# A change to a kernel

A Trainium2 kernel in raw Bass. Each change is traced through the code before it is run; then its result is given, and at the end why.

## The inputs

From the reference program:

~~~python
D_MODEL = 1024
BATCH = 1
SEQ = 256
DEPTH = 2
MLA_HEADS = 8
MLA_Q_RANK = 256
MLA_KV_RANK = 128
MLA_NOPE = 64
MLA_ROPE = 32
MLA_V = 64
ROPE_THETA = 10000.0
GDN_HEADS = 4
GDN_DK = 128
GDN_DV = 128
GDN_CONV = 4
GDN_CHUNK = 64
FOX_HEADS = 8
FOX_DH = 64
FOX_FORGET_BIAS_MEAN = 2.0
N_BRANCH = 3
BRANCH_W = 512
Q_BLOCK = 128
N_EXPERTS = 16
N_GROUPS = 4
TOP_K = 2
GROUP_SCORE_TOPK = 2
D_EXPERT = 512
DN_ALPHA = (2 * DEPTH) ** 0.25
DN_BETA = (8 * DEPTH) ** -0.25
EPS = 1e-6
GDN_QKV = GDN_HEADS * (2 * GDN_DK + GDN_DV)
FOX_QKV = 3 * FOX_HEADS * FOX_DH
IN_SPLITS = (MLA_Q_RANK, MLA_KV_RANK, MLA_ROPE,
             GDN_QKV, GDN_HEADS * GDN_DV, GDN_HEADS, GDN_HEADS,
             FOX_QKV, FOX_HEADS,
             N_BRANCH * D_MODEL)
D_IN = sum(IN_SPLITS)
kernel_name = "hybrid_mla_gdn_fox_grouped_moe_deepnorm"
~~~

The reference program's inputs, by name, type and shape:

~~~text
x: float32 [1, 256, 1024]
positions: int32 [1, 256]
w_in: float32 [2, 1024, 7088]
mla_q_norm: float32 [2, 256]
mla_w_uq: float32 [2, 256, 768]
mla_kv_norm: float32 [2, 128]
mla_w_ukv: float32 [2, 128, 1024]
gdn_conv: float32 [2, 4, 1536]
gdn_a_log: float32 [2, 4]
gdn_dt_bias: float32 [2, 4]
gdn_out_norm: float32 [2, 128]
fox_f_bias: float32 [2, 8]
w_branch: float32 [2, 3, 512, 1024]
w_out: float32 [2, 1024, 1024]
ln1_g: float32 [2, 1024]
ln1_b: float32 [2, 1024]
router_w: float32 [1024, 16]
router_bias: float32 [16]
exp_w_gate: float32 [2, 16, 1024, 512]
exp_w_up: float32 [2, 16, 1024, 512]
exp_w_down: float32 [2, 16, 512, 1024]
ln2_g: float32 [2, 1024]
ln2_b: float32 [2, 1024]
~~~

## The kernel

This version passes the check below. Parts that the changes do not touch are left out, as marked.

~~~python
from contextlib import ExitStack
import concourse.bass as bass
import numpy as np
from concourse import mybir
F32 = mybir.dt.float32
F32R = mybir.dt.float32r
I32 = mybir.dt.int32
ALU = mybir.AluOpType
ACT = mybir.ActivationFunctionType
AX = mybir.AxisListType
P = 128
D, T, L = 1024, 256, 2
TT = T // P
DK = D // P
Q_RANK, KV_RANK, ROPE, NOPE, HV = 256, 128, 32, 64, 64
H = 8
QH = NOPE + ROPE
FXH = 64 + 16
GH, GC = 4, 64
CONV = 4
E, F = 16, 512
CAP = 64
BW, NB = 512, 3
ALPHA = float((2 * L) ** 0.25)
EPS = 1e-6
MLA_SCALE, FOX_SCALE, GDN_SCALE = QH ** -0.5, 64 ** -0.5, 128 ** -0.5
D_IN = 7088
NEG = -1e30
W_COLS = 520
LOADS = [("in", 0, 416), ("in", 416, 512), ("in", 928, 512), ("in", 1440, 512), ("in", 1952, 520),
# ... lines 31 to 34 left out
NSLOT = 3
PRE = len(LOADS)
assert PRE % NSLOT == 0
PAIRS = E // 2
USES = PRE // NSLOT + PAIRS
J_UQ, J_UKV, J_GATE, J_BR, J_OUT = 8, 9, 10, 16, 19
N_FRONT = 8
PIECES = []
for _j in list(range(N_FRONT)) + list(range(J_GATE, J_BR)):
# ... lines 44 to 46 left out
PIECE = {(j, c): i for i, (j, c, n) in enumerate(PIECES)}
def hi_place(i):
    j, c, n = PIECES[i]
    if j < N_FRONT:
        return ("front", c // P) if n == P else ("small", 1)
    return "small", c // P % 2
HI_BEFORE = {}
for _i in range(len(PIECES)):
    HI_BEFORE[_i] = max((k for k in range(_i) if hi_place(k) == hi_place(_i)), default=None)
C_ID, C_TRIBD, C_ONES, C_ONESBD, C_TRI, C_LVL = 0, 128, 256, 384, 512, 640
LEVELS = (1, 2, 4, 8, 16, 32)
C_CAUS = C_LVL + 128 * len(LEVELS)
C_ROT = C_CAUS + 384
C_SLOT = C_ROT + 128
C_MISC = C_SLOT + CAP
C_END = C_MISC + 32
PR = 2 + 1 + 1 + CONV * 12
R_QN, R_KVN, R_ON, R_CONV = 0, 2, 3, 4
# ... lines 65 to 98 left out
PT_LAG = 3
# ... lines 100 to 135 left out
MIX = interleaved()
FRONT = [f"xa{i}" for i in range(4)] + ["cq", "ckv"] + [f"gp{i}" for i in range(6)] + ["gz0", "gz1", "abT"] + \
    ["fq0", "gab", "fq1", "fk0", "fk1", "crms", "fv0", "fv1", "fT"] + [f"mq{i}" for i in range(4)] + ["ff"] + \
    [f"mr{i}" for i in range(4)] + ["mkr"] + [f"mk{i}" for i in range(4)] + ["mv0", "mv1", "fF"]
BACK = [f"br{n}_{j}" for n in range(NB) for j in range(4)] + [f"wo{h}_{t}" for t in range(TT) for h in range(2)] + \
    [f"xb{i}" for i in range(4)] + ["rt", "rp"]
NBANK = 8
FIXED = {"XG0": 0, "XG1": 1, "XT0": 0, "XT1": 1, "Y0": 4, "Y1": 5, "Y2": 6, "Y3": 7}
BANK_ORDER = FRONT + MIX + BACK
BANK, BEFORE = {}, [0] * NBANK
for _i, _name in enumerate(BANK_ORDER + list(FIXED)):
    _b = FIXED.get(_name, _i % NBANK)
    BANK[_name] = (_b, BEFORE[_b])
    BEFORE[_b] += 1
PAIR = {"GU0": (2, 0), "HG0": (3, 0), "DN0": (3, 1), "GU1": (2, 1), "XG0": (0, 0), "XG1": (1, 0), "HG1": (3, 2),
        "XT0": (0, 1), "XT1": (1, 1), "DN1": (3, 3)}
PER_PAIR = [2, 2, 2, 4]
AFTER = [BEFORE[b] + PAIRS * (PER_PAIR[b] if b < 4 else 0) for b in range(NBANK)]
DENSE = {"G0": (0, 0), "U0": (1, 0), "G1": (2, 0), "U1": (3, 0), "HT0": (4, 0), "HT1": (5, 0),
         "D0_0": (6, 0), "D0_1": (7, 0), "D1_0": (6, 1), "D1_1": (7, 1)}
PER_DENSE = [1, 1, 1, 1, 1, 1, 2, 2]
EVENTS = """xh_ready hi_made lo_made hi_used rows_ready pad_zero conv_ready silu_ready crstd_ready cn_ready small_neg small_ln gexp_ready small_ready
# ... lines 158 to 161 left out
def build(nc, x, positions, w_in, w_uq, w_ukv, w_branch, w_out, w_gate, w_up, w_down, router_w,
          param_rows, row_params, ln_params, consts, out):
    ctx = ExitStack()
    with ctx:
        def sb(name, shape, dt=F32):
            return ctx.enter_context(nc.sbuf_tensor(name, shape, dt))
        def sem(name):
            return ctx.enter_context(nc.semaphore(name))
        with nc.sbuf_tensor("W", [P, NSLOT, DK * W_COLS], F32) as W, nc.sbuf_tensor("xT", [P, DK, T], F32) as xT, \
                nc.sbuf_tensor("gate_lo", [P, 16, T], F32) as gate_lo:
# ... lines 172 to 176 left out
        x_tok = sb("x_tok", [P, TT, D])
# ... lines 178 to 198 left out
        rw = sb("rw", [P, DK, E])
# ... lines 200 to 203 left out
        lnst = sb("lnst", [P, 8])
        over_flag = sb("over_flag", [P, 1], I32)
        carved = [0]
        def carve(a, b):
            lo = carved[0]
            carved[0] += a * b
            return gdn_mem[:, lo:lo + a * b].rearrange("p (a b) -> p a b", b=b)
# ... lines 211 to 213 left out
        def slot_mem(s, rows, n):
            flat = W[:, s, 0:rows * n] if s < NSLOT else gdn_mem[:, (s - NSLOT) * DK * F:(s - NSLOT) * DK * F + rows * n]
            return flat.rearrange("p (k n) -> p k n", n=n)
# ... lines 217 to 222 left out
        LT, AT = gA[:, 0:8, :], gA[:, 8:16, :]
        RK, WT = gR[:, 0:8, :], gR[:, 8:16, :]
# ... lines 225 to 228 left out
        KD = cv[:, 4:8, :].rearrange("p a (b c) -> p (a b) c", c=P)
        RV = cv[:, 8:12, :].rearrange("p a (b c) -> p (a b) c", c=P)
# ... lines 231 to 237 left out
        merged = mq
        brtmp = mk[:, 0:4, :].rearrange("p (a b) c -> p a (b c)", b=2)
        res = fq[:, :, :].rearrange("p (t a) c -> p t (a c)", t=TT)
        lnp = fk[:, :, :].rearrange("p (t a) c -> p t (a c)", t=TT)
# ... lines 242 to 249 left out
        G = hi_front[:, 7, 256:512].rearrange("p (t c) -> p t c", t=TT)
# ... lines 251 to 268 left out
        def level(n):
            return cst[:, C_LVL + P * n:C_LVL + P * n + P]
        def misc(i, lo=0, hi=P, n=1):
            return cst[lo:hi, C_MISC + i:C_MISC + i + n]
        bank = [ctx.enter_context(nc.psum_tensor(f"bank{i}", [P, 512], F32)) for i in range(NBANK)]
        filled = [sem(f"filled{i}") for i in range(NBANK)]
        drained = [sem(f"drained{i}") for i in range(NBANK)]
        ev = {name: sem(name) for name in EVENTS}
        act_chain, dve_chain = sem("act_chain"), sem("dve_chain")
        w_loaded = [sem(f"w_loaded{i}") for i in range(2 * NSLOT)]
        w_free = [sem(f"w_free{i}") for i in range(2 * NSLOT)]
        gdn_mem_free, gdn_mem_seen = sem("gdn_mem_free"), sem("gdn_mem_seen")
        consts_loaded, x_loaded = sem("consts_loaded"), sem("x_loaded")
        rows_turned, pcols_ready = sem("rows_turned"), sem("pcols_ready")
        rope_chain, rope_in, rope_sin, rope_ready = sem("rope_chain"), sem("rope_in"), sem("rope_sin"), sem("rope_ready")
        dve_start = sem("dve_start")
        load_seen, turn_seen = sem("load_seen"), sem("turn_seen")
        over_known, over_seen = sem("over_known"), sem("over_seen")
        dense_loaded = [sem(f"dense_loaded{i}") for i in range(NSLOT)]
        dense_free = [sem(f"dense_free{i}") for i in range(NSLOT)]
        layer_done, layer_seen, layer_go, stored = sem("layer_done"), sem("layer_seen"), sem("layer_go"), sem("stored")
        def hi_half(i):
            kind, b = hi_place(i)
            n = PIECES[i][2]
            return hi_front[:, :, b * P:b * P + n] if kind == "front" else w_hi[:, b, :, 0:n]
        def piece_of_w(i):
            j, c, n = PIECES[i]
            return slot_mem(j % NSLOT, DK, LOADS[j][2])[:, :, c:c + n]
        def lo_half(i, cols=None):
            j, c, n = PIECES[i]
            return W_lo[:, j % NSLOT, 0:DK * LOADS[j][2]].rearrange("p (k n) -> p k n", k=DK)[:, :, c:c + (cols or n)]
        def claim(pe, name):
            b, k = BANK[name]
            if k:
                pe.wait_ge(drained[b], k)
            return bank[b]
        def full(name):
            return filled[BANK[name][0]]
        def free(name):
            return drained[BANK[name][0]]
        def arrived(eng, name):
            b, k = BANK[name]
            eng.wait_ge(filled[b], k + 1)
            return bank[b]
        def landed(eng, name):
            b, k = BANK[name]
            eng.wait_ge(drained[b], k + 1)
        def gate_tile(c):
            return gate_lo[:, c, :] if c < 16 else gate_hi[:, c - 16, :]
        def claim_p(pe, i, name):
            b, k = PAIR[name]
            pe.wait_ge(drained[b], i * PER_PAIR[b] + (BEFORE[b] + k))
            return bank[b]
        def arrived_p(eng, i, name):
            b, k = PAIR[name]
            eng.wait_ge(filled[b], i * PER_PAIR[b] + (BEFORE[b] + k + 1))
            return bank[b]
        def landed_p(eng, i, name):
            b, k = PAIR[name]
            eng.wait_ge(drained[b], i * PER_PAIR[b] + (BEFORE[b] + k + 1))
        def full_p(name):
            return filled[PAIR[name][0]]
        def free_p(name):
            return drained[PAIR[name][0]]
        def arrived_d(eng, e, name):
            b, k = DENSE[name]
            eng.wait_ge(filled[b], e * PER_DENSE[b] + (AFTER[b] + k + 1))
            return bank[b]
        def landed_d(eng, e, name):
            b, k = DENSE[name]
            eng.wait_ge(drained[b], e * PER_DENSE[b] + (AFTER[b] + k + 1))
        def overflow(eng, l):
            eng.wait_ge(over_known, l + 1)
            eng.sem_inc(over_seen, 1)
            return eng.value_load(over_flag[0:1, 0:1], min_val=0, max_val=1)
        block = ctx.enter_context(nc.Block())
        N_CONST = 5
        @block.sync
        def _(sp):
# ... lines 348 to 355 left out
            with sp.Fori(0, L) as l:
                for j, (kind, c0, n) in enumerate(LOADS):
# ... lines 358 to 367 left out
                        src = w_out[bass.ds(l, 1), :, c0:c0 + n].rearrange("l (k p) n -> p (l k) n", p=P)
                    rows = src.shape[1]
                    dst = W[:, s, 0:rows * n].rearrange("p (k n) -> p k n", n=n)
                    sp.wait_ge(w_free[s], l * USES + (k + 1))
                    sp.dma_start(dst, src).then_inc(w_loaded[s], 16)
                sp.wait_ge(gdn_mem_free, l + 1)
                sp.sem_inc(gdn_mem_seen, 1)
                with sp.Fori(0, PAIRS) as i:
                    for odd in range(2):
                        for m, (wt, n) in enumerate(((w_gate, F), (w_up, F), (w_down, D))):
                            s = m if odd else m + NSLOT
                            src = wt[bass.ds(l * E + i * 2 + odd, 1), :, :].rearrange("e (k p) n -> p (e k) n", p=P)
                            if odd:
                                sp.wait_ge(w_free[s], l * USES + i + (PRE // NSLOT + 1))
                            else:
                                sp.wait_ge(w_free[s], l * PAIRS + i + 1)
                            sp.dma_start(slot_mem(s, src.shape[1], n), src).then_inc(w_loaded[s], 16)
                with sp.If(overflow(sp, l)):
                    with sp.Fori(0, E) as e:
                        for s, (wt, n) in enumerate(((w_gate, F), (w_up, F), (w_down, D))):
                            src = wt[bass.ds(l * E + e, 1), :, :].rearrange("e (k p) n -> p (e k) n", p=P)
                            dst = W[:, s, 0:src.shape[1] * n].rearrange("p (k n) -> p k n", n=n)
                            sp.wait_ge(dense_free[s], e + 1)
                            sp.dma_start(dst, src).then_inc(dense_loaded[s], 16)
                    for s in range(2):
                        sp.wait_ge(dense_free[s], E + 1)
                    sp.sem_inc(ev["dense_done_sp"], 1)
            sp.wait_ge(layer_go, L)
            sp.dma_start(out.rearrange("(t p) d -> p t d", p=P), x_tok[:, :, :]).then_inc(stored, 16)
            sp.wait_ge(stored, 16)
        @block.tensor
        def _(pe):
            def group(o, pairs, release=None):
                for i, (a, b) in enumerate(pairs):
                    mm = pe.matmul(o, a, b, start=i == 0, stop=i == len(pairs) - 1)
                    if i == 0 and release is not None:
                        mm.then_inc(w_free[release], 1)
                return mm
            def turn(o, src, release=None):
                mm = pe.transpose(o, src, ident)
                if release is not None:
                    mm.then_inc(w_free[release], 1)
                return mm
            pe.wait_ge(consts_loaded, 16 * N_CONST)
            pe.transpose(bank[7][:, 0:L * PR], prow[0:L * PR, :], cst[0:L * PR, 0:L * PR]).then_inc(rows_turned, 1)
            pe.wait_ge(x_loaded, 16)
            pe.wait_ge(pcols_ready, 1)
            with pe.Fori(0, L) as l:
                def weights(j, n):
                    s = j % NSLOT
                    pe.wait_ge(w_loaded[s], l * (16 * USES) + 16 * (j // NSLOT + 1))
                    rows = {J_UQ: 2, J_UKV: 1}.get(j, 4 if J_BR <= j < J_OUT else DK)
                    return W[:, s, 0:rows * n].rearrange("p (k n) -> p k n", n=n)
                def turn_x(kind, first):
                    for i in range(4):
                        t, k0 = i // 2, 4 * (i % 2)
                        o = claim(pe, f"{kind}{i}")
                        if kind == "xb":
                            pe.wait_ge(ev["x_normed_b" if i % 2 else "x_normed_a"], t + 1)
                        for k in range(k0, k0 + 4):
                            mm = turn(o[:, (k - k0) * P:(k - k0 + 1) * P], x_tok[:, t, k * P:(k + 1) * P],
                                      first if i == 0 and k == 0 else None)
                        mm.then_inc(full(f"{kind}{i}"), 1)
                turn_x("xa", 2)
                pe.wait_ge(ev["xh_ready"], 4)
                def product(o, i, release=None):
                    hi, lo = hi_half(i), lo_half(i)
                    pe.wait_ge(ev["hi_made"], i + 1)
                    for k in range(DK):
                        mm = pe.matmul(o, hi[:, k, :], xh[:, k, :], start=k == 0, stop=False)
                        if k == 0 and release is not None:
                            mm.then_inc(w_free[release], 1)
                    if i == 0:
                        for b in range(4):
# ... lines 442 to 449 left out
                def pair(name, i, release=None):
                    o = claim(pe, name)
                    product(o[:, 0:T], i, release)
                    product(o[:, T:2 * T], i + 1).then_inc(full(name), 1)
# ... lines 454 to 464 left out
                def turn_small(name, src, turned_from):
                    landed(pe, turned_from)
                    o = claim(pe, name)
                    for t in range(TT):
                        mm = pe.transpose(o[:, 8 * t:8 * t + 8], src[:, t * P:(t + 1) * P], cst[0:8, C_ID:C_ID + 8])
                    mm.then_inc(full(name), 1)
# ... lines 471 to 679 left out
                for n in range(NB):
# ... lines 681 to 687 left out
                    for i in range(4):
                        o = claim(pe, f"br{n}_{i}")
                        for c in range(2):
                            m = 2 * i + c
                            mm = group(o[:, c * T:(c + 1) * T], [(w[:, k, m * P:(m + 1) * P], oT[n][:, k, :]) for k in range(4)],
                                       (j - 1) % NSLOT if m == 0 else None)
                        mm.then_inc(full(f"br{n}_{i}"), 1)
                pe.wait_ge(ev["merged_ready"], 4)
                for t in range(TT):
                    for i in range(2):
                        w = weights(J_OUT + i, 512)
                        o = claim(pe, f"wo{i}_{t}")
                        release = (J_OUT - 1) % NSLOT if t == i == 0 else J_OUT % NSLOT if t == i == 1 else None
                        group(o[:, :], [(merged[:, k, t * P:(t + 1) * P], w[:, k, :]) for k in range(DK)],
                              release).then_inc(full(f"wo{i}_{t}"), 1)
                turn_x("xb", None)
                for i in range(4):
                    landed(pe, f"xb{i}")
                o = claim(pe, "rt")
                for t in range(TT):
                    mm = group(o[:, t * E:(t + 1) * E], [(xT[:, k, t * P:(t + 1) * P], rw[:, k, :]) for k in range(DK)])
                mm.then_inc(full("rt"), 1)
                pe.wait_ge(ev["route_mask"], 1)
                o = claim(pe, "rp")
                mask = rtt[:, 2, 0:2 * E]
                group(o[:, 0:E], [(tri, mask[:, 0:E])])
                group(o[:, E:2 * E], [(ones, mask[:, 0:E]), (tri, mask[:, E:2 * E])])
                group(o[:, 2 * E:3 * E], [(ones, mask[:, 0:E]), (ones, mask[:, E:2 * E])]).then_inc(full("rp"), 1)
                def gather(names, release=(None, None)):
                    for half, (o, done) in enumerate(names):
                        c = slice(512 * half, 512 * half + 512)
                        for t in range(TT):
                            mm = pe.matmul(o[:, :], G[:, t, :], xt_hi[:, t, c], start=t == 0, stop=False)
                            if t == 0 and release[half] is not None:
                                mm.then_inc(w_free[release[half]], 1)
                            mm = pe.matmul(o[:, :], G[:, t, :], xt_lo[:, t, c], start=False, stop=t == TT - 1)
                        mm.then_inc(done, 1)
                def turn_gathered(o, half):
                    for c in range(4):
                        mm = turn(o[:, c * P:(c + 1) * P], xg[:, 512 * half + c * P:512 * half + (c + 1) * P])
                    return mm
                def scatter(release=(None, None)):
                    done = []
                    for t in range(TT):
                        for half in range(2):
                            mm = pe.matmul(bank[4 + 2 * t + half][:, :], scat[:, t * P:(t + 1) * P],
                                           oe[:, 512 * half:512 * half + 512], start=False, stop=True, skip_group_check=True)
                            if t == 0 and release[half] is not None:
                                mm.then_inc(w_free[release[half]], 1)
                            done.append(mm)
                    return done
# ... lines 739 to 751 left out
                    def weights_e(m, rows, n):
                        if odd:
                            pe.wait_ge(w_loaded[m], l * (16 * USES) + i * 16 + 16 * (PRE // NSLOT + 1))
                        else:
                            pe.wait_ge(w_loaded[s0 + m], l * (16 * PAIRS) + i * 16 + 16)
                        return slot_mem(s0 + m, rows, n)
# ... lines 758 to 809 left out
                        def claim_d(name):
                            b, k = DENSE[name]
                            pe.wait_ge(drained[b], e * PER_DENSE[b] + (AFTER[b] + k))
                            return bank[b]
                        def weights_d(s, rows, n):
                            pe.wait_ge(dense_loaded[s], e * 16 + 16)
                            return W[:, s, 0:rows * n].rearrange("p (k n) -> p k n", n=n)
# ... lines 817 to 843 left out
        eps = misc(29)
        def rstd(t):
            return lnst[:, 4 * t + 2:4 * t + 3]
        def halves(ap, n=2):
            return ap.rearrange("p (a b) -> p a b", a=n)
        @block.scalar
        def _(act):
# ... lines 851 to 855 left out
            with act.Fori(0, L) as l:
                count = [0]
                def link(ins):
                    count[0] += 1
                    ins.then_inc(act_chain, 1)
                    act.wait_ge(act_chain, count[0])
                def turned(kind, i):
                    t, k0 = i // 2, 4 * (i % 2)
                    o = arrived(act, f"{kind}{i}")
                    act.activation(xT[:, k0:k0 + 4, t * P:(t + 1) * P], halves(o[:, :], 4), ACT.Copy).then_inc(free(f"{kind}{i}"), 1)
                def make_hi(*pieces):
                    for i in pieces:
                        j, c, n = PIECES[i]
                        if c == 0:
                            act.wait_ge(w_loaded[j % NSLOT], l * (16 * USES) + 16 * (j // NSLOT + 1))
                            act.sem_inc(load_seen, 1)
                        if HI_BEFORE[i] is not None:
                            act.wait_ge(ev["hi_used"], HI_BEFORE[i] + 1)
                        act.activation(hi_half(i), piece_of_w(i), ACT.Copy).then_inc(ev["hi_made"], 1)
# ... lines 875 to 945 left out
                def exps(a):
                    landed(act, f"S{a}")
                    for i, (lo, hi) in enumerate(((0, P), (P, P + T))):
                        ins = act.activation(sm[:, a % 4, lo:hi], sm[:, a % 4, lo:hi], ACT.Exp, scale=-1.0,
                                             bias=att[:, 0, 2 * a + i:2 * a + i + 1], accum_out=att[:, 1, 2 * a + i:2 * a + i + 1])
                    ins.then_inc(ev["p_exp"], 1)
# ... lines 952 to 1016 left out
                def row_exp(t):
                    act.wait_ge(ev["decay_diff"], t + 1)
                    o = arrived(act, f"gcb{t}")
                    act.activation(EGC[:, 4 * t:4 * t + 4, :], halves(o[:, :], 4), ACT.Exp).then_inc(free(f"gcb{t}"), 1)
                for name in MIX:
                    step_act(name)
                arrived(act, f"S{2 * H - 1}")
                act.dma_start(lnp[:, :, :], ln_params[bass.ds(l * 2, 1), :, :].rearrange("l a d -> (l a) d")
                              .partition_broadcast(P)).then_inc(ev["lnp_loaded"], 16)
                for n in range(NB):
                    g = gate_lo[:, 8 * n:8 * n + 8, :] if n < 2 else gate_hi
                    landed(act, f"gate{8 * n + 7}")
                    for i in range(2):
                        act.activation(g[:, 4 * i:4 * i + 4, :], g[:, 4 * i:4 * i + 4, :], ACT.Sigmoid).then_inc(ev["gates_sig"], 1)
                act.preload_act_table_set("natural_log_exp_and_others")
                def norm_rstd(which):
                    for t in range(TT):
                        act.wait_ge(ev["ln_var"], 2 * which + t + 1)
                        link(act.activation(rstd(t), lnst[:, 4 * t + 1:4 * t + 2], ACT.Ln, bias=eps))
                        act.activation(rstd(t), rstd(t), ACT.Exp, scale=-0.5).then_inc(ev["ln_rstd"], 1)
                norm_rstd(0)
                act.wait_ge(ev["x_normed_a"], 2)
                act.wait_ge(ev["x_normed_b"], 2)
                act.dma_start(lnp[:, :, :], ln_params[bass.ds(l * 2 + 1, 1), :, :].rearrange("l a d -> (l a) d")
                              .partition_broadcast(P)).then_inc(ev["lnp_loaded"], 16)
                turned("xb", 0)
                turned("xb", 2)
                for t in range(TT):
                    act.activation(xt_hi[:, t, :], x_tok[:, t, :], ACT.Copy).then_inc(ev["xt_hi_made"], 1)
                o = arrived(act, "rt")
                act.activation(rtt[:, 0, 0:2 * E], o[:, 0:2 * E], ACT.Sigmoid).then_inc(free("rt"), 1)
                for half in range(2):
                    o = arrived(act, f"XG{half}")
# ... lines 1050 to 1061 left out
                with act.If(overflow(act, l)):
                    with act.Fori(0, E) as e:
                        for t in range(TT):
                            o = arrived_d(act, e, f"G{t}")
                            b, k = DENSE[f"U{t}"]
                            act.wait_ge(drained[b], e * PER_DENSE[b] + (AFTER[b] + k))
                            act.activation(dense_s[:, t, :], o[:, :], ACT.Silu).then_inc(drained[DENSE[f"G{t}"][0]], 1)
                        for t in range(TT):
                            o = arrived_d(act, e, f"HT{t}")
                            act.activation(hT[:, t, :, :], halves(o[:, :], 4), ACT.Copy).then_inc(drained[DENSE[f"HT{t}"][0]], 1)
                act.preload_act_table_set("natural_log_exp_and_others")
                norm_rstd(1)
                act.drain().then_inc(layer_done, 1)
                act.wait_ge(layer_go, l + 1)
        @block.vector
        def _(dve):
            dve.wait_ge(rows_turned, 1)
            dve.tensor_copy(pcols_all[:, :], bank[7][:, 0:L * PR]).then_inc(pcols_ready, 1)
            dve.wait_ge(consts_loaded, 16 * N_CONST)
            ang, turns, rest = rtmp[64:96, 0, :], rtmp[64:96, 1, :], rope_s[64:96, :]
            start = [0]
            def rope_link(ins):
                start[0] += 1
                ins.then_inc(dve_start, 1)
                dve.wait_ge(dve_start, start[0])
# ... lines 1087 to 1102 left out
            with dve.Fori(0, L) as l:
                count = [0]
                def link(ins):
                    count[0] += 1
                    ins.then_inc(dve_chain, 1)
                    dve.wait_ge(dve_chain, count[0])
# ... lines 1109 to 1111 left out
                def turned(kind, i):
                    t, k0 = i // 2, 4 * (i % 2)
                    o = arrived(dve, f"{kind}{i}")
                    dve.tensor_copy(xT[:, k0:k0 + 4, t * P:(t + 1) * P], halves(o[:, :], 4)).then_inc(free(f"{kind}{i}"), 1)
# ... lines 1116 to 1121 left out
                def make_lo(*pieces):
                    for i in pieces:
                        dve.wait_ge(ev["hi_made"], i + 1)
                        dve.tensor_tensor(lo_half(i), piece_of_w(i), hi_half(i).bitcast(F32), ALU.subtract).then_inc(ev["lo_made"], 1)
# ... lines 1126 to 1173 left out
                def spread(dst, cols, done):
                    dve.tensor_copy(dst.rearrange("p (t h) c -> p t h c", t=TT),
                                    small[:, 4, :, cols:cols + 4].unsqueeze(3).broadcast_to([P, TT, 4, P])).then_inc(ev[done], 1)
                spread(gB[:, :, :], 0, "gb_ready")
                def both(ap):
                    return ap[64:96, :].unsqueeze(1).broadcast_to([32, 2, T])
# ... lines 1180 to 1196 left out
                def rows4(ap):
                    return ap.unsqueeze(2).broadcast_to([P, 4, P])
                def masks4(ap, n=8):
                    return ap.unsqueeze(1).broadcast_to([P, n, P])
                def probabilities(a):
                    dve.wait_ge(ev["p_exp"], a + 1)
                    link(dve.reciprocal(att[:, 2, 2 * a:2 * a + 2], att[:, 1, 2 * a:2 * a + 2]))
                    for i, (lo, hi) in enumerate(((0, P), (P, P + T))):
                        ins = dve.tensor_scalar(sm[:, a % 4, lo:hi], sm[:, a % 4, lo:hi],
                                                att[:, 2, 2 * a + i:2 * a + i + 1], None, ALU.mult)
                    ins.then_inc(ev["p_ready"], 1)
# ... lines 1208 to 1341 left out
                dve.sem_inc(gdn_mem_free, 1)
                def statistics(t, i):
                    ins = dve.bn_stats(bnst[:, t, i, :], res[:, t, 512 * i:512 * i + 512])
                    if i:
                        link(ins)
                        dve.bn_aggr(lnst[:, 4 * t:4 * t + 2], bnst[:, t, :, :].rearrange("p a b -> p (a b)")).then_inc(ev["ln_var"], 1)
                def norm(which):
                    dve.wait_ge(ev["lnp_loaded"], 16 * (which + 1))
                    for t in range(TT):
                        dve.wait_ge(ev["ln_rstd"], 2 * which + t + 1)
                        a, b = res[:, t, 0:512], res[:, t, 512:D]
                        dve.tensor_scalar(b, b, lnst[:, 4 * t:4 * t + 1], rstd(t), ALU.subtract, ALU.mult).then_inc(ev["ln_scaled"], 1)
                        link(dve.tensor_scalar(a, a, lnst[:, 4 * t:4 * t + 1], rstd(t), ALU.subtract, ALU.mult))
                        link(dve.tensor_tensor(a, a, lnp[:, 0, 0:512], ALU.mult))
                        dve.tensor_tensor(x_tok[:, t, 0:512], a, lnp[:, 1, 0:512], ALU.add).then_inc(ev["x_normed_a"], 1)
                for t in range(TT):
                    for i in range(2):
                        c = slice(512 * i, 512 * i + 512)
                        o = arrived(dve, f"wo{i}_{t}")
                        dve.scalar_tensor_tensor(res[:, t, c], x_tok[:, t, c], ALPHA, o[:, :], ALU.mult, ALU.add)\
                           .then_inc(free(f"wo{i}_{t}"), 1)
                        landed(dve, f"wo{i}_{t}")
                        statistics(t, i)
                norm(0)
                turned("xb", 1)
                turned("xb", 3)
                for t in range(TT):
                    dve.wait_ge(ev["xt_hi_made"], t + 1)
                    dve.tensor_tensor(xt_lo[:, t, :], x_tok[:, t, :], xt_hi[:, t, :].bitcast(F32), ALU.subtract)\
                       .then_inc(ev["xt_lo_made"], 1)
                landed(dve, "rt")
                score = rtt[:, 0, 0:32]
                sel, flag, tmp = rtt[:, 1, 0:32], rtt[:, 2, 0:32], rtt[:, 3, 0:32]
                big, big2 = rtt[:, 4, :], rtt[:, 5, :]
                gsc, gfl, den = rtt[:, 6, 0:8], rtt[:, 6, 8:16], rtt[:, 6, 16:18]
                rb = rowb[:, L * 16:L * 16 + E].unsqueeze(1).broadcast_to([P, TT, E])
                link(dve.tensor_tensor(halves(sel), halves(score), rb, ALU.add))
                def best(values, n, limit, out_flag):
                    vj = values.rearrange("p (g e) -> p g e", e=4).unsqueeze(2).broadcast_to([P, n, 4, 4])
                    vi = values.rearrange("p (g e) -> p g e", e=4).unsqueeze(3).broadcast_to([P, n, 4, 4])
                    b1 = big[:, 0:16 * n].rearrange("p (g i j) -> p g i j", i=4, j=4)
                    b2 = big2[:, 0:16 * n].rearrange("p (g i j) -> p g i j", i=4, j=4)
                    dve.tensor_tensor(b1, vj, vi, ALU.is_gt)
                    link(dve.tensor_tensor(b2, vj, vi, ALU.is_equal))
                    b2r = big2[:, 0:16 * n].rearrange("p (g m) -> p g m", m=16)
                    link(dve.tensor_tensor(b2r, b2r, misc(12, n=16).unsqueeze(1).broadcast_to([P, n, 16]), ALU.mult))
                    link(dve.tensor_tensor(big[:, 0:16 * n], big[:, 0:16 * n], big2[:, 0:16 * n], ALU.add))
                    link(dve.tensor_reduce(tmp[:, 0:4 * n], big[:, 0:16 * n].rearrange("p (m j) -> p m j", j=4), AX.X, ALU.add))
                    link(dve.tensor_scalar(out_flag, tmp[:, 0:4 * n], limit - 0.5, None, ALU.is_lt))
# ... lines 1391 to 1405 left out
                dve.tensor_reduce(over[:, 0:1], o[:, 2 * E:3 * E], AX.X, ALU.max).then_inc(free("rp"), 1)
# ... lines 1407 to 1411 left out
                def col(tile, t, e):
                    return tile[:, t, e:e + 1] if isinstance(e, int) else tile[:, t, bass.ds(e, 1)]
                def gather_matrix(e):
                    for t in range(TT):
                        for odd in range(2):
                            ins = dve.tensor_scalar(G[:, t, CAP * odd:CAP * odd + CAP], cst[:, C_SLOT:C_SLOT + CAP],
                                                    col(slot, t, e + odd), None, ALU.is_equal)
                    ins.then_inc(ev["g_made"], 1)
# ... lines 1420 to 1442 left out
                        r = CAP * odd
                        dve.tensor_copy(oe[r:r + CAP, 0:512], o[0:CAP, :])
                        dve.tensor_copy(oe[r:r + CAP, 512:D], o[CAP:P, :]).then_inc(free_p(f"DN{odd}"), 1)
                dve.wait_ge(ev["x_normed_b"], 2)
                for t in range(TT):
                    for i in range(2):
                        o = arrived(dve, f"Y{2 * t + i}")
                        c = slice(512 * i, 512 * i + 512)
                        dve.scalar_tensor_tensor(res[:, t, c], x_tok[:, t, c], ALPHA, o[:, :], ALU.mult, ALU.add)\
                           .then_inc(free(f"Y{2 * t + i}"), 1)
                for i in range(4):
                    landed(dve, f"Y{i}")
                with dve.If(overflow(dve, l)):
                    with dve.Fori(0, E) as e:
                        for t in range(TT):
                            landed_d(dve, e, f"G{t}")
                            o = arrived_d(dve, e, f"U{t}")
                            dve.tensor_tensor(dense_h[:, t, :], o[:, :], dense_s[:, t, :], ALU.mult)\
                               .then_inc(drained[DENSE[f"U{t}"][0]], 1)
                        for t in range(TT):
                            for i in range(2):
                                o = arrived_d(dve, e, f"D{t}_{i}")
                                b, k = DENSE[f"D{t}_{i}"]
                                dve.wait_ge(drained[b], e * PER_DENSE[b] + (AFTER[b] + k - 1))
                                part = res[:, t, 512 * i:512 * i + 512]
                                dve.scalar_tensor_tensor(part, o[:, :], comb_over[:, t, bass.ds(e, 1)], part, ALU.mult, ALU.add)\
                                   .then_inc(drained[b], 1)
                    for b in (6, 7):
                        dve.wait_ge(drained[b], AFTER[b] + 2 * E)
                for t in range(TT):
                    for i in range(2):
                        statistics(t, i)
                norm(1)
                dve.drain().then_inc(layer_done, 1)
                dve.wait_ge(layer_go, l + 1)
        @block.gpsimd
        def _(pool):
            with pool.Fori(0, L) as l:
# ... lines 1481 to 1511 left out
                for which in range(2):
                    pool.wait_ge(ev["lnp_loaded"], 16 * (which + 1))
                    for t in range(TT):
                        b = res[:, t, 512:D]
                        pool.wait_ge(ev["ln_scaled"], 2 * which + t + 1)
                        pool.tensor_tensor(b, b, lnp[:, 0, 512:D], ALU.mult).then_inc(ev["ln_b_mult"], 1)
                        pool.wait_ge(ev["ln_b_mult"], 2 * which + t + 1)
                        pool.tensor_tensor(x_tok[:, t, 512:D], b, lnp[:, 1, 512:D], ALU.add).then_inc(ev["x_normed_b"], 1)
                pool.drain()
                pool.wait_ge(layer_done, l * 3 + 3)
                pool.sem_inc(layer_seen, 1)
                for s in filled + drained + list(ev.values()) + [act_chain, dve_chain] + dense_loaded + dense_free:
                    pool.sem_clear(s)
                pool.sem_inc(layer_go, 1)
def kernel(x, positions, w_in, mla_q_norm, mla_w_uq, mla_kv_norm, mla_w_ukv, gdn_conv, gdn_a_log, gdn_dt_bias,
           gdn_out_norm, fox_f_bias, w_branch, w_out, ln1_g, ln1_b, router_w, router_bias,
           exp_w_gate, exp_w_up, exp_w_down, ln2_g, ln2_b):
    import concourse.bacc as _bacc
    from concourse.bass_utils import run_bass_kernel_spmd as _run
    def arr(a):
        return np.ascontiguousarray(a)
    rows = []
    for l in range(L):
        rows += [arr(mla_q_norm[l]).reshape(2, P), arr(mla_kv_norm[l]).reshape(1, P), arr(gdn_out_norm[l]).reshape(1, P),
                 arr(gdn_conv[l]).reshape(CONV * 12, P)]
    row_params = np.concatenate([np.concatenate([arr(gdn_a_log[l]), arr(gdn_dt_bias[l]), arr(fox_f_bias[l])]) for l in range(L)]
                                + [arr(router_bias)])
    ln_params = np.concatenate([np.stack([arr(g[l]), arr(b[l])])[None] for l in range(L)
                                for g, b in ((ln1_g, ln1_b), (ln2_g, ln2_b))])
    arrays = {
        "x": arr(x).reshape(T, D), "positions": arr(positions).reshape(T), "w_in": arr(w_in), "w_uq": arr(mla_w_uq),
        "w_ukv": arr(mla_w_ukv), "w_branch": arr(w_branch), "w_out": arr(w_out),
        "w_gate": arr(exp_w_gate).reshape(L * E, D, F), "w_up": arr(exp_w_up).reshape(L * E, D, F),
        "w_down": arr(exp_w_down).reshape(L * E, F, D), "router_w": arr(router_w), "param_rows": np.concatenate(rows),
        "row_params": row_params, "ln_params": ln_params, "consts": constants(),
    }
    nc = _bacc.Bacc("TRN2", target_bir_lowering=False, num_devices=1, dynamic_dma_scratch_size=1024)
    args = {n: nc.dram_tensor(f"in_{n}", a.shape, mybir.dt.from_np(a.dtype), kind="ExternalInput").ap() for n, a in arrays.items()}
    o = nc.dram_tensor("out", (T, D), F32, kind="ExternalOutput").ap()
    build(nc, *args.values(), o)
    r = _run(nc, [{f"in_{n}": a for n, a in arrays.items()}], core_ids=[0])
    return np.asarray(r.results[0]["out"]).reshape(1, T, D)
~~~

## The check

Each version is built for the chip and then run in the instruction-level simulator with its race detector on. The run must end, and the outputs must be finite and agree with the reference within bounds. A version can fail by a data race, a semaphore race, a deadlock, NaN or inf, wrong values, a read of memory that it has not written, or a refusal by the build. The simulator fills memory that was never written with NaN and refuses most reads of bytes that still belong to an earlier tile.

## Change 1, to the kernel above

~~~diff
--- before.py
+++ after.py
@@ -37,6 +37,7 @@
 assert PRE % NSLOT == 0
 PAIRS = E // 2
 USES = PRE // NSLOT + PAIRS
+FREED = [USES, USES, USES + 1]
 J_UQ, J_UKV, J_GATE, J_BR, J_OUT = 8, 9, 10, 16, 19
 N_FRONT = 8
 PIECES = []
@@ -137,8 +138,7 @@
 FRONT = [f"xa{i}" for i in range(4)] + ["cq", "ckv"] + [f"gp{i}" for i in range(6)] + ["gz0", "gz1", "abT"] + \
     ["fq0", "gab", "fq1", "fk0", "fk1", "crms", "fv0", "fv1", "fT"] + [f"mq{i}" for i in range(4)] + ["ff"] + \
     [f"mr{i}" for i in range(4)] + ["mkr"] + [f"mk{i}" for i in range(4)] + ["mv0", "mv1", "fF"]
-BACK = [f"br{n}_{j}" for n in range(NB) for j in range(4)] + [f"wo{h}_{t}" for t in range(TT) for h in range(2)] + \
-    [f"xb{i}" for i in range(4)] + ["rt", "rp"]
+BACK = [f"br{n}_{j}" for n in range(NB) for j in range(4)] + ["wo0_0", "wo1_0", "wo0_1", "xb0", "xb1", "wo1_1", "rt", "xb2", "xb3", "rp"]
 NBANK = 8
 FIXED = {"XG0": 0, "XG1": 1, "XT0": 0, "XT1": 1, "Y0": 4, "Y1": 5, "Y2": 6, "Y3": 7}
 BANK_ORDER = FRONT + MIX + BACK
@@ -275,6 +275,10 @@
         drained = [sem(f"drained{i}") for i in range(NBANK)]
         ev = {name: sem(name) for name in EVENTS}
         act_chain, dve_chain = sem("act_chain"), sem("dve_chain")
+        dense_loaded = [sem(f"dense_loaded{i}") for i in range(NSLOT)]
+        dense_free = [sem(f"dense_free{i}") for i in range(NSLOT)]
+        of_a_layer = sorted(s.num for s in filled + drained + list(ev.values()) + [act_chain, dve_chain] + dense_loaded + dense_free)
+        assert of_a_layer == list(range(of_a_layer[0], of_a_layer[0] + len(of_a_layer)))
         w_loaded = [sem(f"w_loaded{i}") for i in range(2 * NSLOT)]
         w_free = [sem(f"w_free{i}") for i in range(2 * NSLOT)]
         gdn_mem_free, gdn_mem_seen = sem("gdn_mem_free"), sem("gdn_mem_seen")
@@ -284,8 +288,6 @@
         dve_start = sem("dve_start")
         load_seen, turn_seen = sem("load_seen"), sem("turn_seen")
         over_known, over_seen = sem("over_known"), sem("over_seen")
-        dense_loaded = [sem(f"dense_loaded{i}") for i in range(NSLOT)]
-        dense_free = [sem(f"dense_free{i}") for i in range(NSLOT)]
         layer_done, layer_seen, layer_go, stored = sem("layer_done"), sem("layer_seen"), sem("layer_go"), sem("stored")
         def hi_half(i):
             kind, b = hi_place(i)
@@ -297,6 +299,8 @@
         def lo_half(i, cols=None):
             j, c, n = PIECES[i]
             return W_lo[:, j % NSLOT, 0:DK * LOADS[j][2]].rearrange("p (k n) -> p k n", k=DK)[:, :, c:c + (cols or n)]
+        def view(name):
+            return bank[BANK[name][0]]
         def claim(pe, name):
             b, k = BANK[name]
             if k:
@@ -368,20 +372,24 @@
                         src = w_out[bass.ds(l, 1), :, c0:c0 + n].rearrange("l (k p) n -> p (l k) n", p=P)
                     rows = src.shape[1]
                     dst = W[:, s, 0:rows * n].rearrange("p (k n) -> p k n", n=n)
-                    sp.wait_ge(w_free[s], l * USES + (k + 1))
+                    sp.wait_ge(w_free[s], l * FREED[s] + (k + 1))
                     sp.dma_start(dst, src).then_inc(w_loaded[s], 16)
                 sp.wait_ge(gdn_mem_free, l + 1)
                 sp.sem_inc(gdn_mem_seen, 1)
-                with sp.Fori(0, PAIRS) as i:
+                def load_pair(i, first):
                     for odd in range(2):
                         for m, (wt, n) in enumerate(((w_gate, F), (w_up, F), (w_down, D))):
                             s = m if odd else m + NSLOT
                             src = wt[bass.ds(l * E + i * 2 + odd, 1), :, :].rearrange("e (k p) n -> p (e k) n", p=P)
                             if odd:
-                                sp.wait_ge(w_free[s], l * USES + i + (PRE // NSLOT + 1))
+                                extra = m == 2 and not first
+                                sp.wait_ge(w_free[s], l * FREED[m] + i + (PRE // NSLOT + 1 + extra))
                             else:
                                 sp.wait_ge(w_free[s], l * PAIRS + i + 1)
                             sp.dma_start(slot_mem(s, src.shape[1], n), src).then_inc(w_loaded[s], 16)
+                load_pair(0, True)
+                with sp.Fori(1, PAIRS) as i:
+                    load_pair(i, False)
                 with sp.If(overflow(sp, l)):
                     with sp.Fori(0, E) as e:
                         for s, (wt, n) in enumerate(((w_gate, F), (w_up, F), (w_down, D))):
@@ -418,15 +426,16 @@
                     pe.wait_ge(w_loaded[s], l * (16 * USES) + 16 * (j // NSLOT + 1))
                     rows = {J_UQ: 2, J_UKV: 1}.get(j, 4 if J_BR <= j < J_OUT else DK)
                     return W[:, s, 0:rows * n].rearrange("p (k n) -> p k n", n=n)
-                def turn_x(kind, first):
-                    for i in range(4):
+                def turn_x(kind, first, only=None):
+                    tiles = range(4) if only is None else (2 * only, 2 * only + 1)
+                    for i in tiles:
                         t, k0 = i // 2, 4 * (i % 2)
                         o = claim(pe, f"{kind}{i}")
                         if kind == "xb":
                             pe.wait_ge(ev["x_normed_b" if i % 2 else "x_normed_a"], t + 1)
                         for k in range(k0, k0 + 4):
                             mm = turn(o[:, (k - k0) * P:(k - k0 + 1) * P], x_tok[:, t, k * P:(k + 1) * P],
-                                      first if i == 0 and k == 0 else None)
+                                      first if i == tiles[0] and k == 0 else None)
                         mm.then_inc(full(f"{kind}{i}"), 1)
                 turn_x("xa", 2)
                 pe.wait_ge(ev["xh_ready"], 4)
@@ -693,20 +702,24 @@
                                        (j - 1) % NSLOT if m == 0 else None)
                         mm.then_inc(full(f"br{n}_{i}"), 1)
                 pe.wait_ge(ev["merged_ready"], 4)
-                for t in range(TT):
+                def project_out(i, t, release):
+                    w = weights(J_OUT + i, 512)
+                    o = claim(pe, f"wo{i}_{t}")
+                    group(o[:, :], [(merged[:, k, t * P:(t + 1) * P], w[:, k, :]) for k in range(DK)],
+                          release).then_inc(full(f"wo{i}_{t}"), 1)
+                def route(t):
                     for i in range(2):
-                        w = weights(J_OUT + i, 512)
-                        o = claim(pe, f"wo{i}_{t}")
-                        release = (J_OUT - 1) % NSLOT if t == i == 0 else J_OUT % NSLOT if t == i == 1 else None
-                        group(o[:, :], [(merged[:, k, t * P:(t + 1) * P], w[:, k, :]) for k in range(DK)],
-                              release).then_inc(full(f"wo{i}_{t}"), 1)
-                turn_x("xb", None)
-                for i in range(4):
-                    landed(pe, f"xb{i}")
-                o = claim(pe, "rt")
-                for t in range(TT):
-                    mm = group(o[:, t * E:(t + 1) * E], [(xT[:, k, t * P:(t + 1) * P], rw[:, k, :]) for k in range(DK)])
-                mm.then_inc(full("rt"), 1)
+                        landed(pe, f"xb{2 * t + i}")
+                    return group(view("rt")[:, t * E:(t + 1) * E], [(xT[:, k, t * P:(t + 1) * P], rw[:, k, :]) for k in range(DK)])
+                project_out(0, 0, (J_OUT - 1) % NSLOT)
+                project_out(1, 0, None)
+                project_out(0, 1, None)
+                turn_x("xb", J_OUT % NSLOT, 0)
+                project_out(1, 1, None)
+                claim(pe, "rt")
+                route(0)
+                turn_x("xb", (J_OUT + 1) % NSLOT, 1)
+                route(1).then_inc(full("rt"), 1)
                 pe.wait_ge(ev["route_mask"], 1)
                 o = claim(pe, "rp")
                 mask = rtt[:, 2, 0:2 * E]
@@ -1029,19 +1042,18 @@
                     for i in range(2):
                         act.activation(g[:, 4 * i:4 * i + 4, :], g[:, 4 * i:4 * i + 4, :], ACT.Sigmoid).then_inc(ev["gates_sig"], 1)
                 act.preload_act_table_set("natural_log_exp_and_others")
-                def norm_rstd(which):
-                    for t in range(TT):
-                        act.wait_ge(ev["ln_var"], 2 * which + t + 1)
-                        link(act.activation(rstd(t), lnst[:, 4 * t + 1:4 * t + 2], ACT.Ln, bias=eps))
-                        act.activation(rstd(t), rstd(t), ACT.Exp, scale=-0.5).then_inc(ev["ln_rstd"], 1)
-                norm_rstd(0)
-                act.wait_ge(ev["x_normed_a"], 2)
-                act.wait_ge(ev["x_normed_b"], 2)
-                act.dma_start(lnp[:, :, :], ln_params[bass.ds(l * 2 + 1, 1), :, :].rearrange("l a d -> (l a) d")
-                              .partition_broadcast(P)).then_inc(ev["lnp_loaded"], 16)
-                turned("xb", 0)
-                turned("xb", 2)
+                def norm_rstd(which, t):
+                    act.wait_ge(ev["ln_var"], 2 * which + t + 1)
+                    link(act.activation(rstd(t), lnst[:, 4 * t + 1:4 * t + 2], ACT.Ln, bias=eps))
+                    act.activation(rstd(t), rstd(t), ACT.Exp, scale=-0.5).then_inc(ev["ln_rstd"], 1)
                 for t in range(TT):
+                    norm_rstd(0, t)
+                    act.wait_ge(ev["x_normed_a"], t + 1)
+                    act.wait_ge(ev["x_normed_b"], t + 1)
+                    if t == 1:
+                        act.dma_start(lnp[:, :, :], ln_params[bass.ds(l * 2 + 1, 1), :, :].rearrange("l a d -> (l a) d")
+                                      .partition_broadcast(P)).then_inc(ev["lnp_loaded"], 16)
+                    turned("xb", 2 * t)
                     act.activation(xt_hi[:, t, :], x_tok[:, t, :], ACT.Copy).then_inc(ev["xt_hi_made"], 1)
                 o = arrived(act, "rt")
                 act.activation(rtt[:, 0, 0:2 * E], o[:, 0:2 * E], ACT.Sigmoid).then_inc(free("rt"), 1)
@@ -1070,7 +1082,8 @@
                             o = arrived_d(act, e, f"HT{t}")
                             act.activation(hT[:, t, :, :], halves(o[:, :], 4), ACT.Copy).then_inc(drained[DENSE[f"HT{t}"][0]], 1)
                 act.preload_act_table_set("natural_log_exp_and_others")
-                norm_rstd(1)
+                for t in range(TT):
+                    norm_rstd(1, t)
                 act.drain().then_inc(layer_done, 1)
                 act.wait_ge(layer_go, l + 1)
         @block.vector
@@ -1345,30 +1358,36 @@
                     if i:
                         link(ins)
                         dve.bn_aggr(lnst[:, 4 * t:4 * t + 2], bnst[:, t, :, :].rearrange("p a b -> p (a b)")).then_inc(ev["ln_var"], 1)
-                def norm(which):
+                def norm(which, tiles):
                     dve.wait_ge(ev["lnp_loaded"], 16 * (which + 1))
-                    for t in range(TT):
+                    for t in tiles:
                         dve.wait_ge(ev["ln_rstd"], 2 * which + t + 1)
                         a, b = res[:, t, 0:512], res[:, t, 512:D]
                         dve.tensor_scalar(b, b, lnst[:, 4 * t:4 * t + 1], rstd(t), ALU.subtract, ALU.mult).then_inc(ev["ln_scaled"], 1)
                         link(dve.tensor_scalar(a, a, lnst[:, 4 * t:4 * t + 1], rstd(t), ALU.subtract, ALU.mult))
                         link(dve.tensor_tensor(a, a, lnp[:, 0, 0:512], ALU.mult))
                         dve.tensor_tensor(x_tok[:, t, 0:512], a, lnp[:, 1, 0:512], ALU.add).then_inc(ev["x_normed_a"], 1)
-                for t in range(TT):
-                    for i in range(2):
-                        c = slice(512 * i, 512 * i + 512)
-                        o = arrived(dve, f"wo{i}_{t}")
-                        dve.scalar_tensor_tensor(res[:, t, c], x_tok[:, t, c], ALPHA, o[:, :], ALU.mult, ALU.add)\
-                           .then_inc(free(f"wo{i}_{t}"), 1)
-                        landed(dve, f"wo{i}_{t}")
-                        statistics(t, i)
-                norm(0)
-                turned("xb", 1)
-                turned("xb", 3)
-                for t in range(TT):
+                def mixed(i, t):
+                    c = slice(512 * i, 512 * i + 512)
+                    o = arrived(dve, f"wo{i}_{t}")
+                    dve.scalar_tensor_tensor(res[:, t, c], x_tok[:, t, c], ALPHA, o[:, :], ALU.mult, ALU.add)\
+                       .then_inc(free(f"wo{i}_{t}"), 1)
+                    landed(dve, f"wo{i}_{t}")
+                    statistics(t, i)
+                def split_x(t):
                     dve.wait_ge(ev["xt_hi_made"], t + 1)
                     dve.tensor_tensor(xt_lo[:, t, :], x_tok[:, t, :], xt_hi[:, t, :].bitcast(F32), ALU.subtract)\
                        .then_inc(ev["xt_lo_made"], 1)
+                mixed(0, 0)
+                mixed(1, 0)
+                norm(0, [0])
+                mixed(0, 1)
+                turned("xb", 1)
+                split_x(0)
+                mixed(1, 1)
+                norm(0, [1])
+                turned("xb", 3)
+                split_x(1)
                 landed(dve, "rt")
                 score = rtt[:, 0, 0:32]
                 sel, flag, tmp = rtt[:, 1, 0:32], rtt[:, 2, 0:32], rtt[:, 3, 0:32]
@@ -1443,6 +1462,7 @@
                         r = CAP * odd
                         dve.tensor_copy(oe[r:r + CAP, 0:512], o[0:CAP, :])
                         dve.tensor_copy(oe[r:r + CAP, 512:D], o[CAP:P, :]).then_inc(free_p(f"DN{odd}"), 1)
+                over_here = overflow(dve, l)
                 dve.wait_ge(ev["x_normed_b"], 2)
                 for t in range(TT):
                     for i in range(2):
@@ -1452,7 +1472,7 @@
                            .then_inc(free(f"Y{2 * t + i}"), 1)
                 for i in range(4):
                     landed(dve, f"Y{i}")
-                with dve.If(overflow(dve, l)):
+                with dve.If(over_here):
                     with dve.Fori(0, E) as e:
                         for t in range(TT):
                             landed_d(dve, e, f"G{t}")
@@ -1472,7 +1492,7 @@
                 for t in range(TT):
                     for i in range(2):
                         statistics(t, i)
-                norm(1)
+                norm(1, range(TT))
                 dve.drain().then_inc(layer_done, 1)
                 dve.wait_ge(layer_go, l + 1)
         @block.gpsimd
@@ -1520,8 +1540,7 @@
                 pool.drain()
                 pool.wait_ge(layer_done, l * 3 + 3)
                 pool.sem_inc(layer_seen, 1)
-                for s in filled + drained + list(ev.values()) + [act_chain, dve_chain] + dense_loaded + dense_free:
-                    pool.sem_clear(s)
+                pool.sem_clear(range(of_a_layer[0], of_a_layer[-1] + 1))
                 pool.sem_inc(layer_go, 1)
 def kernel(x, positions, w_in, mla_q_norm, mla_w_uq, mla_kv_norm, mla_w_ukv, gdn_conv, gdn_a_log, gdn_dt_bias,
            gdn_out_norm, fox_f_bias, w_branch, w_out, ln1_g, ln1_b, router_w, router_bias,
~~~

### Trace

1. The diff, in order.
   - `FREED` is new: per-layer release totals for `w_free[0..2]`.
   - `BACK` gets a new order, so the PSUM banks of `wo1_1`, `xb*` and `rt` move.
   - `dense_loaded`/`dense_free` are allocated earlier, and `of_a_layer` asserts consecutive semaphore numbers.
   - `view` is new.
   - SP: `w_free` thresholds use `FREED`; pair 0 is peeled out of the pair loop.
   - PE: `turn_x` takes `only`; the output projection, transposes and router matmuls are interleaved; slot 2 gets one more release.
   - ACT: `norm_rstd(which, t)`, `turned("xb")` and `xt_hi` run per tile.
   - DVE: `mixed`, `norm(which, tiles)` and `split_x` are interleaved; the overflow read moves up.
   - Pool: one ranged clear replaces the loop.

2. Slot arithmetic. J_OUT is 19 with two halves, so PRE is 21, PRE // NSLOT is 7 and USES is 15. Load 18 sits in slot 0, 19 in slot 1, 20 in slot 2. FREED is [15, 15, 16].

3. Does slot 2's count still match? Before the change, `turn_x("xa", 2)` gives 1 and the releases of loads j=2,5,8,11,14,17 bring it to 7. The old wait for the odd expert of pair i was `l*15 + i + 8`, and 15 per layer leaves 8 releases after the 7. The pair code is left out, but pair 0 could only proceed if an eighth release came before its odd load, and the next layer's `xa` frees the last pair's data. So pair i releases slot 2 once, before its odd `w_down` arrives. Now `turn_x("xb", (J_OUT + 1) % NSLOT, 1)` adds one: 8 before the pairs, 16 per layer.
   - Pair 0 waits `l*16 + 8`, met by the xb2 transpose.
   - Pair 1 waits `l*16 + 1 + 9` = 10: 8, plus pair 0's, plus pair 1's release, which is the one that frees pair 0's data.
   - Pair 7 waits 16, pair 7's own release.
   - Layer 1, load k=0 waits 17: 16 plus `xa`. The counts agree.

4. Are the releases late enough? Slot 1 (load 19) is read by `project_out(0, 0)` and `project_out(0, 1)`; its release rides on the first xb0 transpose, issued after both. Slot 2 is read by `project_out(1, 0)` and `(1, 1)`; its release rides on the first xb2 transpose, later than both. The Trainium skill's TensorE page says matmuls complete in program order, so these increments follow the last reads. Slot 0 keeps its release on wo0_0, after the branch reads. Slots 0 and 1 still see one release each here, so 15 stands.

5. The peeled SP loop. With i = 0 the source index is `l*E + 0 + odd`; `extra` is False, so the constant is 8. In the loop from 1 it is 9 for m = 2 and 8 otherwise. PE's `w_loaded` thresholds (`l*240 + i*16 + 128`) count loads, whose number is unchanged.

6. PSUM banks. Old BACK had 12 + 4 + 4 + 2 = 22 names and the new one 12 + 10 = 22, so `BEFORE` totals, `AFTER` and the pair bases match. With r the bank of wo0_0, modulo 8: wo1_0 r+1, wo0_1 r+2, xb0 r+3, xb1 r+4, wo1_1 r+5, rt r+6, xb2 r+7, xb3 r, rp r+1. PE claims in exactly this order. xb3 waits for wo0_0's drain and rp for wo1_0's, both already done by `mixed`. MIX's length is unseen but only rotates r.

7. `rt` as two split groups: `route(0)` writes columns 0:16 and `route(1)` 16:32 of one bank, with xb2/xb3 in other banks between. The second start clears bits over the bank but not data, and the first group has finished. Nothing reads the bank until `full("rt")` rises on `route(1)`. Closed.

8. Can the engines stall on each other? Walk:
   - PE issues wo0_0, wo1_0, wo0_1, then waits `x_normed_a` ≥ 1.
   - DVE does `mixed(0,0)`, `mixed(1,0)`, raising `ln_var` to 1; ACT answers with `ln_rstd` 1; `norm(0,[0])` raises `ln_scaled` and `x_normed_a` to 1; Pool raises `x_normed_b` to 1.
   - PE does xb0, xb1, wo1_1. ACT drains xb0 and makes `xt_hi` tile 0. DVE does `mixed(0,1)` (wo0_1 long filled), drains xb1, splits tile 0, then `mixed(1,1)`.
   - PE's `route(0)` waits for xb0 and xb1 drained: both done. xb2 waits `x_normed_a` ≥ 2, from `norm(0,[1])` after `ln_rstd` 2. ACT reaches `norm_rstd(0,1)` after its tile-0 work, then drains xb2; DVE drains xb3.
   - `route(1)` follows. No cycle.

9. Data hazards in the new interleaving. `mixed(1,0)` reads x_tok tile 0 before `norm(0,[0])` overwrites it on DVE; Pool's half follows `ln_scaled`, a later DVE increment. `mixed(*,1)` reads tile 1 only. `bn_stats` reads res after `landed`; `bn_aggr` follows `link`, and its mean is read after `ln_rstd`, hence after `ln_var`. `split_x(t)` reads x_tok after `xt_hi_made` t+1, and ACT raised that only after both `x_normed` counts reached t+1.

10. Could the second `lnp` DMA overwrite parameters still in use? It is issued at t == 1, after `x_normed_a` and `x_normed_b` are 2, so all which = 0 reads are over. `norm(0,[1])` waits for 16, before that DMA exists; which = 1 waits for 32.

11. xT tile 0 is written while `project_out(1,1)` runs, which reads merged and W, not xT; `route` reads after `landed`. `xt_hi`/`xt_lo` tile 0 are also written earlier than before, alongside wo1_1's reads of merged (mq). Their declarations are left out, so aliasing with mq cannot be examined here; nothing printed places them there.

12. The overflow read. `over_here` is loaded after the pair loop and used after the Y reads; between them DVE has only waits and tensor instructions. `over_known`'s producer is unseen, but the flag comes from routing counts taken before the pairs, and SP, PE and ACT wait on the same count. The later `x_normed_b` wait needs only Pool work finished long before.

13. The clear. The list is filled, drained, ev, the two chains, dense_loaded, dense_free, now allocated back to back, and the assert demands no gap, so the range holds exactly the same set. It stands after `layer_done` reaches `l*3 + 3` and before `layer_go`, as the loop did. The range form of `sem_clear` rests on the builder.

14. Weighing. No fault is established. The riskiest new access is the pair-0 `w_down` load into slot 2, now allowed before the expert loop; `turn_x("xb", (J_OUT + 1) % NSLOT, 1)` after `project_out(1, 1, None)` orders it, and `FREED` with `extra` keeps the later counts right. Remaining doubt lies in unseen aliases of `xt_hi`/`xt_lo`. The forecast is a pass.

Verdict before the run: it passes the check (chance of passing: 80 in 100).

### Result

The version passed the check.

## Why change 1 passed

A near version failed with a data race:

~~~text
RaceCondition: Single-core race (core 0)
READ(x_tok) without proper synchronization with prior op WRITE(x_tok) which is Pool instruction #19, but this READ is only synchronized with Pool instructions through #17.
Prior Instruction I-4735 :  PL TensorTensor wait:S[ln_b_mult]>=1 out=[dt.float32@x_tok_set+512:[[2048, 128], [1, 512]]] in=[dt.float32@fq_set+512:[[2048, 128], [1, 512]], dt.float32@fk_set+1536:[[2048, 128], [1, 512]]] op=AluOpType.add  update:S[x_normed_b]++1
Current Instruction I-3598 : ACT Activation out=[dt.float32r@w_hi_set:[[2048, 128], [1, 1024]]] in=[dt.float32@x_tok_set:[[2048, 128], [1, 1024]], 0, 1, 0] func=ActivationFunctionType.Copy  update:S[xt_hi_made]++1
~~~

From that version to this one:

~~~diff
--- before.py
+++ after.py
@@ -1049,7 +1049,7 @@
                 for t in range(TT):
                     norm_rstd(0, t)
+                    act.wait_ge(ev["x_normed_a"], t + 1)
+                    act.wait_ge(ev["x_normed_b"], t + 1)
                     if t == 1:
-                        act.wait_ge(ev["x_normed_a"], 2)
-                        act.wait_ge(ev["x_normed_b"], 2)
                         act.dma_start(lnp[:, :, :], ln_params[bass.ds(l * 2 + 1, 1), :, :].rearrange("l a d -> (l a) d")
                                       .partition_broadcast(P)).then_inc(ev["lnp_loaded"], 16)
~~~

The place most easily broken is ACT's new per-tile copy, `act.activation(xt_hi[:, t, :], x_tok[:, t, :], ACT.Copy)`. For t = 0 it reads all 1024 columns, and two engines write them: DVE columns 0:512 (`x_normed_a`), Pool columns 512:1024 (`x_normed_b`).

The lines `act.wait_ge(ev["x_normed_a"], t + 1)` and `act.wait_ge(ev["x_normed_b"], t + 1)`, run for every t, order both writers before the read.

The near version waited only inside `if t == 1:`. On tile 0 its sole order came through `turned("xb", 0)`. PE fills xb0 after waiting for `x_normed_a` alone, since the `b` wait belongs to odd `i` (xb1 and xb3), so Pool's half was not covered.

The message names that pair. I-4735 is Pool's add to `x_tok_set+512` of 512 columns, its wait being `ln_b_mult` >= 1, Pool instruction #19. I-3598 is the ACT copy of 1024 columns, synchronized only through #17.

The rule, from the message, is that a read must be synchronized with the prior write. The code shows which semaphore does it. For t = 1 the near version already waited for 2 and 2.

That the remaining moved code is sound rests on this pass.

On a chip. No chip run of this version is shown, and a pass in the simulator leaves that open.

The trace in hindsight. Step 9 decided it: "ACT raised that only after both x_normed counts reached t+1" states the order that the near version lacked on tile 0. It came in while testing DVE's `split_x`; ACT's own read was not set out as a separate risk, and step 14 ranked the slot 2 load as riskiest instead.

Step 11's open doubt is partly settled: the message shows `xt_hi` in `w_hi_set`, not in `mq`. The place of `xt_lo` is still not printed, and only the pass speaks for it.

Step 3 inferred one slot 2 release per pair from left-out code. Step 12 took PE's overflow wait from left-out code. Step 13 left the range form of `sem_clear` to the builder. The pass agrees with all three.

To carry over. When a whole-tensor stage is split per tile, check that each reader waits, itself or through another engine's waits, on every engine that writes a part of what it reads, for the first tile as well as the last; an order that comes through a third engine may cover only one writer's half.
